# A change to a kernel

A Trainium2 kernel in Tile. Each change is traced through the code before it is run; then its result is given, and at the end why.

## The inputs

From the reference program:

~~~python
D_MODEL = 2048
BATCH = 1
SEQ = 256
DEPTH = 1
CHUNK = 64
SB_HEADS = 8
SB_HEAD_DIM = 128
SB_WIDTH = SB_HEADS * SB_HEAD_DIM
Q_BLOCK = 128
SGU_GROUPS = 8
SGU_GROUP_DIM = 128
SGU_WIDTH = SGU_GROUPS * SGU_GROUP_DIM
SGU_BLOCK = 128
N_BRANCHES = 2
IN_COLS = 3 * SB_WIDTH + 2 * SGU_WIDTH + N_BRANCHES * D_MODEL
N_GROUPS = 4
EXPERTS_PER_GROUP = 8
N_EXPERTS = N_GROUPS * EXPERTS_PER_GROUP
TOP_K_INNER = 2
D_EXPERT = 512
EXPERT_BLOCK = 128
LN_EPS = 1e-5
DEEPNORM_ALPHA = (2.0 * DEPTH) ** 0.25
DEEPNORM_BETA = (8.0 * DEPTH) ** -0.25
kernel_name = "chunk_causal_hybrid_sb_sgu_hmoe_deepnorm"
_drawn_inputs = setup_inputs
def setup_inputs(seed: int = 0) -> dict:
    key = jax.random.key(seed)
    ks = jax.random.split(key, 24)
    f32 = jnp.float32
    d = D_MODEL
    def nrm(k, shape, scale):
        return jax.random.normal(k, shape, f32) * scale
    return {
        "x": nrm(ks[0], (BATCH, SEQ, d), 1.0),
        "c": nrm(ks[1], (BATCH, d), 1.0),
        "w_ada": nrm(ks[2], (DEPTH, d, 6 * d), d ** -0.5),
        "b_ada": nrm(ks[3], (DEPTH, 6 * d), 0.01),
        "w_in": nrm(ks[4], (DEPTH, d, IN_COLS), d ** -0.5),
        "sgu_w": nrm(ks[5], (DEPTH, SGU_GROUPS, SGU_BLOCK, SGU_BLOCK), 0.5 * SGU_BLOCK ** -0.5),
        "sgu_b": 1.0 + nrm(ks[6], (DEPTH, SGU_GROUPS, SGU_BLOCK), 0.02),
        "sgu_ln_g": 1.0 + nrm(ks[7], (DEPTH, SGU_WIDTH), 0.02),
        "sgu_ln_b": nrm(ks[8], (DEPTH, SGU_WIDTH), 0.02),
        "w_proj_a": nrm(ks[9], (DEPTH, SB_WIDTH, d), SB_WIDTH ** -0.5),
        "w_proj_b": nrm(ks[10], (DEPTH, SGU_WIDTH, d), SGU_WIDTH ** -0.5),
        "w_out": nrm(ks[11], (DEPTH, d, d), DEEPNORM_BETA * d ** -0.5),
        "ln1_g": 1.0 + nrm(ks[12], (DEPTH, d), 0.02),
        "ln1_b": nrm(ks[13], (DEPTH, d), 0.02),
        "w_group": nrm(ks[14], (DEPTH, d, N_GROUPS), d ** -0.5),
        "b_group": nrm(ks[15], (DEPTH, N_GROUPS), 0.01),
        "w_router": nrm(ks[16], (DEPTH, d, N_EXPERTS), d ** -0.5),
        "b_router": nrm(ks[17], (DEPTH, N_EXPERTS), 0.01),
        "w_gate": nrm(ks[18], (DEPTH, N_EXPERTS, d, D_EXPERT), d ** -0.5),
        "w_up": nrm(ks[19], (DEPTH, N_EXPERTS, d, D_EXPERT), d ** -0.5),
        "w_down": nrm(ks[20], (DEPTH, N_EXPERTS, D_EXPERT, d), DEEPNORM_BETA * D_EXPERT ** -0.5),
        "ln2_g": 1.0 + nrm(ks[21], (DEPTH, d), 0.02),
        "ln2_b": nrm(ks[22], (DEPTH, d), 0.02),
    }
def setup_inputs(seed=0):
    import zlib
    import numpy as np
    out = dict(_drawn_inputs(seed))
    spreads = {}
    factors = {'b_ada': 4.654,
     'sgu_b': 8.0,
     'sgu_ln_g': 36.078,
     'sgu_ln_b': 36.112,
     'b_group': 64.0,
     'b_router': 19.984,
     'ln2_g': 7.489,
     'ln2_b': 7.803}
    for name, (base, spread) in spreads.items():
        noise = np.random.default_rng([zlib.crc32(name.encode()), seed]).standard_normal(out[name].shape)
        drawn = base * np.exp(spread * noise) if base else spread * noise
        out[name] = __import__('jax').numpy.asarray(drawn.astype(out[name].dtype))
    for name, factor in factors.items():
        out[name] = (out[name] * factor).astype(out[name].dtype)
    return out
~~~

## The kernel

This version passes the check below. Parts that the changes do not touch are left out, as marked.

~~~python
import math
from contextlib import ExitStack
import concourse.bass as bass
import concourse.tile as tile
from concourse import mybir
from concourse._compat import with_exitstack
F32 = mybir.dt.float32
F32R = mybir.dt.float32r
I32 = mybir.dt.int32
AF = mybir.ActivationFunctionType
ALU = mybir.AluOpType
AX = mybir.AxisListType
D = 2048
KT = 16
NT = 2
T = 256
H = 8
G = 8
NE = 32
EPS = 1e-5
ALPHA = 2.0 ** 0.25
FAR = 1000.0
NST = 4
NW = 6
# ... lines 25 to 36 left out
def trunk_kernel(ctx, tc, x, c_t, w_ada1, w_ada2, b_ada, b_adac, w_in, sgu_wt, sgu_b, sgu_ln, w_pr, w_o, w_r, b_r,
                 w_gu, w_down, ln1_c, ln1_g, ln1_b, ln2_g, ln2_b, out):
    nc = tc.nc
    E = mybir.EngineType
    ctx.enter_context(tc.manual_schedule(engines={E.SP, E.Pool}))
    cp = ctx.enter_context(tc.tile_pool(name="consts", bufs=1))
    wk = ctx.enter_context(tc.tile_pool(name="work", bufs=1))
    ps = ctx.enter_context(tc.tile_pool(name="psum", bufs=1, space=bass.MemoryType.PSUM))
    V, S, P, TE = nc.vector, nc.scalar, nc.gpsimd, nc.tensor
    def m8(name, dt=F32):
        return wk.tile([128, D], dt, name=name, tag="m8", bufs=NM8)
    def w8(name, dt=F32):
        return wk.tile([128, D], dt, name=name, tag="w", bufs=NW)
    def k4(name, dt=F32):
        return wk.tile([128, 1024], dt, name=name, tag="k4", bufs=1)
    def k2(name, dt=F32):
        return wk.tile([128, 512], dt, name=name, tag="k2", bufs=4)
    def k1(name, dt=F32):
        return wk.tile([128, 256], dt, name=name, tag="k1", bufs=5)
    def pa(name):
        return ps.tile([128, 512], F32, name=name, tag="pa", bufs=4)
    def pb(name):
        return ps.tile([128, 512], F32, name=name, tag="pb", bufs=4)
    def blocks(t, n=4):
        return [t[:, 512 * i:512 * (i + 1)] for i in range(n)]
    def row_bcast(v):
        return bass.AP(tensor=v.tensor, offset=v.offset, ap=[[0, 128], [1, D]])
    ring = [cp.tile([128, D], F32, name=f"ring{i}") for i in range(NST)]
    at = [0]
    def chunk(src, cond=None):
        t = ring[at[0] % len(ring)]
        at[0] += 1
        dst = t if len(src.shape) == 2 else t.rearrange("p (a b) -> p a b", a=src.shape[1])
        if cond is None:
            nc.sync.dma_start(dst, src)
        else:
            nc.sync.dma_start(dst, src, cond=cond)
        return t
    cact = cp.tile([128, KT], F32, name="cact")
    S.dma_start(cact, c_t)
    bcol = cp.tile([128, 6 * KT], F32, name="bcol")
    S.dma_start(bcol, b_adac)
    brc = cp.tile([36, 1], F32, name="brc")
    S.dma_start(brc, b_r)
    lnc = cp.tile([128, 2, G], F32, name="lnc")
    S.dma_start(lnc, sgu_ln)
    wr = cp.tile([128, KT, 36], F32, name="wr")
    S.dma_start(wr, w_r)
    l1c = cp.tile([128, 3, KT], F32, name="l1c")
    S.dma_start(l1c[:, 0:2], ln1_c)
    ones = cp.tile([128, 128], F32, name="ones")
    V.memset(ones, 1.0)
    V.memset(l1c[:, 2:3], 1.0)
    before = cp.tile([128, 128], F32, name="before")
    P.affine_select(before, ones, [[1, 128]], ALU.is_gt, 0.0, base=0, channel_multiplier=-1)
    notbefore = cp.tile([128, 128], F32, name="notbefore")
    V.tensor_scalar(notbefore, before, -1.0, 1.0, op0=ALU.mult, op1=ALU.add)
    ident = cp.tile([128, 128], F32, name="ident")
    P.affine_select(ident, ones, [[1, 128]], ALU.is_equal, 0.0, base=0, channel_multiplier=-1)
    quart = cp.tile([128, 1], F32, name="quart")
    V.memset(quart, 0.0)
    for r in range(4):
        V.memset(quart[32 * r:32 * r + 1], 1.0)
    eps = cp.tile([128, 1], F32, name="eps")
    V.memset(eps, EPS)
    desc = cp.tile([128, 8], F32, name="desc")
    P.iota(desc, pattern=[[-1, 8]], base=8, channel_multiplier=0, allow_small_or_imprecise_dtypes=True)
    slotc = cp.tile([128, 11], F32, name="slotc")
    V.memset(slotc, -1.0)
    for r in range(4):
        P.iota(slotc[32 * r:32 * r + 32, 0:1], pattern=[[0, 1]], base=0, channel_multiplier=1,
               allow_small_or_imprecise_dtypes=True)
    for h in range(2):
        P.iota(slotc[64 * h:64 * h + 64, 1 + h:9:2], pattern=[[64, 4]], base=32, channel_multiplier=1,
# ... lines 111 to 116 stand in the diff
    V.tensor_scalar(bcol[:, 4 * KT:5 * KT], bcol[:, 4 * KT:5 * KT], 1.0, None, op0=ALU.add)
    def stats(parts, name):
        st = wk.tile([128, 4, 6], F32, name=f"st_{name}", tag="st", bufs=4)
        for i, p in enumerate(parts):
            V.bn_stats(st[:, i], p)
        return moments(st, len(parts), name)
    def moments(st, n, name):
        mv = wk.tile([128, 4], F32, name=f"mv_{name}", tag="mv", bufs=4)
        V.bn_aggr(mv[:, 0:2], st[:, :n])
        S.activation(mv[:, 3:4], mv[:, 1:2], AF.Sqrt, bias=eps)
        V.reciprocal(mv[:, 2:3], mv[:, 3:4])
        return mv
    nT = [m8(f"nT{i}") for i in range(2)]
    def turn_x():
        X = []
        for n in range(NT):
            t = m8(f"x{n}")
            nc.sync.dma_start(t, x[n * 128:(n + 1) * 128])
            X.append(t)
        for n in range(NT):
            mv = stats(blocks(X[n]), f"x{n}")
            V.tensor_scalar(X[n], X[n], mv[:, 0:1], mv[:, 2:3], op0=ALU.subtract, op1=ALU.mult)
        for kp in range(8):
            pt = pb(f"pt{kp}")
            for k in range(2):
                for n in range(NT):
                    TE.transpose(pt[:, k * 256 + n * 128:k * 256 + (n + 1) * 128],
                                 X[n][:, (2 * kp + k) * 128:(2 * kp + k + 1) * 128], ident)
            S.copy(nT[kp // 4][:, (kp % 4) * 512:(kp % 4 + 1) * 512], pt)
    def split(w):
        wh, wl = w8("wh", F32R), w8("wl", F32R)
        S.copy(wh, w)
        V.tensor_sub(wl, w, wh)
        return wh, wl
    def split_out(dh, dl, src):
        S.copy(dh, src)
        V.tensor_sub(dl, src, dh)
    def mm3(acc, lh, ll, rh, rl, first, last):
        TE.matmul(acc, lh, rh, start=first, stop=False)
        TE.matmul(acc, lh, rl, start=False, stop=False)
        TE.matmul(acc, ll, rh, start=False, stop=last)
    big = wk.tile([128, KT * SLOTS], F32R, name="hT", tag="big", bufs=1)
    hh, hl = big[:, :2 * D], big[:, 2 * D:4 * D]
    def hT(part, kt, c0=0, c1=256):
        return part[:, kt * 256 + c0:kt * 256 + c1]
    w_at = [0]
    def in_chunk():
        i = w_at[0]
        w_at[0] += 1
        return split(chunk(w_in[i]))
    def row_part(accs, parts, kts, w, c0, first, last):
        wh, wl = parts
        for k, kt in enumerate(kts):
            s = slice(k * w + c0, k * w + c0 + 512)
            for n in range(NT):
                mm3(accs[n], hT(hh, kt, n * 128, n * 128 + 128), hT(hl, kt, n * 128, n * 128 + 128),
                    wh[:, s], wl[:, s], first and k == 0, last and kt == kts[-1])
    def col_part(accs, parts, kts, w, c0):
        wh, wl = parts
        for t in range(4):
            for k, kt in enumerate(kts):
                s = slice(k * w + c0 + t * 128, k * w + c0 + (t + 1) * 128)
                mm3(accs[t // 2][:, (t % 2) * 256:(t % 2 + 1) * 256], wh[:, s], wl[:, s], hT(hh, kt), hT(hl, kt),
                    k == 0, kt == kts[-1])
    def col_tile(name, parts=None):
        wh, wl = parts or in_chunk()
        acc = pa(name)[:, :256]
        for kt in range(KT):
            s = slice(kt * 128, (kt + 1) * 128)
            mm3(acc, wh[:, s], wl[:, s], hT(hh, kt), hT(hl, kt), kt == 0, kt == KT - 1)
        return acc
    cols = {n: cp.tile([128, KT], F32, name=n) for n in ("sh1", "sc1", "sh2", "sc2")}
    def ada_part(v, src, k0, wd):
        pg = pb(f"pg{v}")
        comp = k2(f"comp{v}")[:, :wd]
        for i, a in enumerate(src):
            w = chunk(a)
            for k in range(D // wd):
                kt = D // wd * i + k
                col, ws = csg[:, kt:kt + 1], w[:, wd * k:wd * (k + 1)]
                if v == 1:
                    j = kt % 4
                    TE.matmul(pg[32 * j:32 * j + 32, :wd], col.to_broadcast([128, 32]), ws, start=kt < 4, stop=kt >= 12)
                elif kt == 0:
                    V.tensor_scalar(comp, ws, col, None, op0=ALU.mult)
                else:
                    V.scalar_tensor_tensor(comp, ws, col, comp, op0=ALU.mult, op1=ALU.add)
            if i < len(src) - 1:
                yield
        nb = wd // 128
        if v == 1:
            S.copy(comp, pg[:, :wd])
            pg = pb("pcols")
        for b in range(nb):
            TE.matmul(pg[:, b:b + 1], comp[:, b * 128:(b + 1) * 128], quart if v == 1 else ones[:, 0:1],
                      start=True, stop=True)
        V.tensor_add(cols["sc1" if v == 1 else "sh1"][:, k0:k0 + nb], pg[:, 0:nb],
                     bcol[:, v * KT + k0:v * KT + k0 + nb])
# ... lines 215 to 223 left out
    sva = [[pa(f"sv{g}{n}") for n in range(NT)] for g in range(2)]
    def park(dst, acc, first):
        if first:
            S.copy(dst, acc)
        else:
            V.tensor_add(dst, dst, acc)
    def in_stage(kts):
        w = D // len(kts)
        first, last = kts[0] == 0, kts[-1] == KT - 1
# ... lines 233 to 236 left out
        for dst in (None, sut, qT, kT_, vtv):
            for g in range(2):
                c0 = g * 512 % w
# ... lines 240 to 253 left out
    gate1, gate2 = [None], [None]
# ... lines 255 to 293 left out
    def grow(extra):
        nonlocal ring
        r = at[0] % len(ring)
        ring = ring[r:] + ring[:r] + extra
        at[0] = 0
    def shrink(gone):
        nonlocal ring
        r = at[0] % len(ring)
        ring = [t for t in ring[r:] + ring[:r] if not any(t is g for g in gone)]
        at[0] = 0
# ... lines 304 to 308 left out
    for kts, ahead, pace in (((0, 1), ada_half(1), PACE0), ((2, 3), ada_stage(1), PACE2),
                             (range(4, 8), ada_stage(2), PACE1), (range(8, 12), ada_stage(3), PACE3)):
# ... lines 311 to 317 left out
    nc.sync.dma_start(bsg, bass.AP(tensor=sgu_b.tensor, offset=sgu_b.offset, ap=[[0, 128], [1, 1024]]))
    last = in_stage(range(12, 16))
# ... lines 320 to 338 left out
    for n in range(NT):
        mv = stats(blocks(svv[:, n], 2), f"sv{n}")
# ... lines 341 to 408 left out
    heads.enter_context(tc.manual_schedule(engines={E.PE, E.Activation, E.DVE}))
# ... lines 410 to 413 left out
    for b in range(4):
# ... lines 415 to 424 left out
        S.copy(kept[2 * b + 1], acc)
# ... lines 426 to 435 left out
    def mT(part, kt, c0=0, c1=256):
        return part[kt // 8][:, (kt % 8) * 256 + c0:(kt % 8) * 256 + c1]
    for i in range(KT):
# ... lines 439 to 446 left out
        wh, wl = split(chunk(w_pr[i]))
        for b, (oh, ol, sg) in enumerate(((oah, oal, sa), (obh, obl, sb))):
            acc = pa(f"pr{i}{b}")[:, :256]
            for k in range(8):
                s = slice((b * 8 + k) * 128, (b * 8 + k + 1) * 128)
                t = slice(k * 256, (k + 1) * 256)
                mm3(acc, wh[:, s], wl[:, s], oh[:, t], ol[:, t], k == 0, k == 7)
            V.tensor_mul(sg, sg, acc)
        P.tensor_add(sa, sa, sb)
        split_out(mT(mh, i), mT(ml, i), sa)
        ada_step(ADAM[i])
    big = wk.tile([128, KT * SLOTS], F32, name="tl", tag="big", bufs=1)
    t_ = [big[:, n * D:(n + 1) * D] for n in range(NT)]
    l1g, l1b = big[:, 2 * D:3 * D], big[:, 3 * D:4 * D]
    for n in range(NT):
        S.dma_start(t_[n], x[n * 128:(n + 1) * 128])
    S.dma_start(l1g, row_bcast(ln1_g))
    S.dma_start(l1b, row_bcast(ln1_b))
    g1 = m8("g1")
    for j in range(4):
        pe = pb("pe")
        TE.matmul(pe, ident[32 * j:32 * j + 32, 32 * j:32 * j + 1].to_broadcast([32, 128]),
                  gate1[0][32 * j:32 * j + 32, :], start=True, stop=True)
        S.copy(g1[:, j * 512:(j + 1) * 512], pe)
    dummy = cp.tile([128, 1], F32, name="dummy")
    st1 = [wk.tile([128, 4, 6], F32, name=f"st_t{n}", tag="st", bufs=4) for n in range(NT)]
    def residual(g, n, acc):
        s = slice(g * 512, (g + 1) * 512)
        y = k2("yt")
        V.tensor_mul(y, acc, g1[:, s])
        V.scalar_tensor_tensor(t_[n][:, s], t_[n][:, s], ALPHA, y, op0=ALU.mult, op1=ALU.add)
        V.bn_stats(st1[n][:, g], t_[n][:, s])
    plT = pb("plT")[:36, :256]
    def turn(kp):
        pt = pb(f"ptr{kp}")
        for k in range(2):
            for n in range(NT):
                TE.transpose(pt[:, k * 256 + n * 128:k * 256 + (n + 1) * 128],
                             t_[n][:, (2 * kp + k) * 128:(2 * kp + k + 1) * 128], ident)
        tT = k2("tT")
        S.copy(tT, pt)
        return tT
    def route(kp, tT):
        for k in range(2):
            kt = 2 * kp + k
            TE.matmul(plT, wr[:, kt], tT[:, k * 256:(k + 1) * 256], start=kt == 0, stop=kt == KT - 1)
    c4 = cp.tile([36, 4], F32, name="c4")
    rowc = cp.tile([128, 4, 36], F32, name="rowc")
    def fold_shift():
        pr0 = pb("pr0")
        for kt in range(KT):
            TE.matmul(pr0[:36, 0:1], wr[:, kt], cols["sh2"][:, kt:kt + 1], start=kt == 0, stop=kt == KT - 1)
        V.tensor_add(c4[:, 3:4], pr0[:36, 0:1], brc)
        V.tensor_mul(wr, wr, cols["sc2"][:, :, None].to_broadcast([128, KT, 36]))
    def fold_scale():
        pr1 = pb("pr1")
        for kt in range(KT):
            TE.matmul(pr1[:36, 0:3], wr[:, kt], l1c[:, :, kt], start=kt == 0, stop=kt == KT - 1)
        V.tensor_copy(c4[:, 0:3], pr1[:36, 0:3])
        V.tensor_mul(wr, wr, l1c[:, 1, :, None].to_broadcast([128, KT, 36]))
    def fold_rows():
        prc = pb("prc")
        for i in range(4):
            TE.transpose(prc[:, i * 64:i * 64 + 36], c4[:, i:i + 1].to_broadcast([36, 128]), ident[:36, :36])
        V.tensor_copy(rowc, prc[:, :256].rearrange("p (i e) -> p i e", i=4)[:, :, :36])
    for g in range(4):
        accs = [pa(f"y{g}{n}") for n in range(NT)]
        for q in range(4):
            wh, wl = split(chunk(w_o[g * 4 + q]))
            for n in range(NT):
                for k in range(4):
                    kt = 4 * q + k
                    s = slice(k * 512, (k + 1) * 512)
# ... lines 520 to 522 left out
            if g < 2 and q in (1, 3):
                (fold_shift, fold_scale, fold_rows, int)[2 * g + q // 2]()
        if g < 3:
            for n in range(NT):
                residual(g, n, accs[n])
        if g == 2:
            S.activation(dummy, st1[1][:, 2, 0:1], AF.Sqrt, bias=eps, scale=0.0)
        if g > 0:
            for kp in (2 * g - 2, 2 * g - 1):
                route(kp, turn(kp))
    ctx.enter_context(tc.manual_schedule(engines={E.PE, E.Activation, E.DVE}))
    xa = [w8(f"xa{n}") for n in range(NT)]
    nh = [m8(f"nh{n}", F32R) for n in range(NT)]
    nl = [m8(f"nl{n}", F32R) for n in range(NT)]
    nst = at[0] % NST
    ring = ring[nst:] + ring[:nst]
    ring += [w8(f"ringw{i}") for i in range(4)] + [m8(f"ringm{i}") for i in range(4)]
# ... lines 540 to 554 stand in the diff
        c = wk.tile([128, 8], F32, name=f"sc{n}", tag=f"sc{n}")
        V.scalar_tensor_tensor(xa[n], xa[n], mv[:, 2:3], l1b, op0=ALU.mult, op1=ALU.add, accum_out=c[:, 0:1])
        V.tensor_scalar(c[:, 1:2], c[:, 0:1], -1.0 / D, None, op0=ALU.mult)
        V.scalar_tensor_tensor(c[:, 6:7], mv[:, 0:1], -1.0, mv[:, 2:3], op0=ALU.mult, op1=ALU.mult)
        sc[n] = (mv, c)
    def norm_b(n):
        c = sc[n][1]
        S.activation(nh[n], xa[n], AF.Square, bias=c[:, 1:2], accum_out=c[:, 2:3])
        S.activation(c[:, 3:4], c[:, 2:3], AF.Sqrt, bias=eps, scale=1.0 / D)
    def norm_c(n):
        mv, c = sc[n]
        V.reciprocal(c[:, 4:5], c[:, 3:4])
        V.tensor_mul(c[:, 5:6], c[:, 1:2], c[:, 4:5])
    def normed(n, dst):
        c = sc[n][1]
        S.activation(dst, xa[n], AF.Identity, bias=c[:, 5:6], scale=c[:, 4:5])
    def part(n):
        mv, c = sc[n]
        V.scalar_tensor_tensor(tmp[:, n], rowc[:, 1], c[:, 6:7], rowc[:, 0], op0=ALU.mult, op1=ALU.add)
        V.scalar_tensor_tensor(tmp[:, n], rowc[:, 2], c[:, 1:2], tmp[:, n], op0=ALU.mult, op1=ALU.add)
        V.scalar_tensor_tensor(lg[:, n], pl[:, n * 64:n * 64 + 36], mv[:, 2:3], tmp[:, n], op0=ALU.mult, op1=ALU.add)
    def rt(shape, name):
        return wk.tile([128] + shape, F32, name=name, tag=name)
    lg = rt([NT, 36], "lg")
    pp = rt([2, NT, NE], "pp")
    rw = rt([2, NT, NE], "rw")
    tmp = pp.rearrange("p a n e -> p (a n e)")[:, :NT * 36].rearrange("p (n e) -> p n e", n=NT)
    residual(3, 0, accs[0])
    mvs = [moments(st1[0], 4, "t0")]
    residual(3, 1, accs[1])
    mvs.append(moments(st1[1], 4, "t1"))
# ... lines 586 to 591 left out
    S.copy(lT[:36], plT)
    pl = pb("pl")
    for n in range(NT):
        TE.transpose(pl[:, n * 64:n * 64 + 36], lT[:36, n * 128:(n + 1) * 128], ident[:36, :36])
    ioslot = k2("ioslot")
    P.iota(ioslot, pattern=[[1, 512]], base=0, channel_multiplier=0, allow_small_or_imprecise_dtypes=True)
# ... lines 598 to 603 left out
    c = sc[0][1]
    V.tensor_scalar(t_[0], xa[0], c[:, 1:2], c[:, 4:5], op0=ALU.add, op1=ALU.mult)
# ... lines 606 to 609 left out
    for n in range(NT):
        P.tensor_sub(nl[n], t_[n], nh[n])
    for n in range(NT):
        V.scalar_tensor_tensor(lg[:, n], lg[:, n], sc[n][1][:, 4:5], rowc[:, 3], op0=ALU.mult, op1=ALU.add)
    eh = rt([3, NE], "eh")
    V.memset(eh[:, 2:3], 0.0)
    def first_max(vals, w, name):
        m = rt([NT, 1], name + "m")
        V.tensor_reduce(m, vals, axis=AX.X, op=ALU.max)
        oh = rt([NT, w], name + "o")
        V.tensor_tensor(oh, vals, m.to_broadcast([128, NT, w]), op=ALU.is_equal)
        V.tensor_mul(oh, oh, desc[:, None, :w].to_broadcast([128, NT, w]))
        f = rt([NT, 1], name + "f")
        V.tensor_reduce(f, oh, axis=AX.X, op=ALU.max)
        V.tensor_tensor(oh, oh, f.to_broadcast([128, NT, w]), op=ALU.is_equal)
# ... lines 625 to 627 left out
    gob = go[:, :, :, None].to_broadcast([128, NT, 4, 8])
    el = rw[:, 0].rearrange("p n (g e) -> p n g e", g=4)
    V.tensor_mul(el, lg[:, :, 4:36].rearrange("p n (g e) -> p n g e", g=4), gob)
    ig = rt([NT, 8], "ig")
    V.tensor_reduce(ig, el.rearrange("p n g e -> p n e g"), axis=AX.X, op=ALU.add)
    m1, o1 = first_max(ig, 8, "e1")
    ig2 = rt([NT, 8], "ig2")
    V.scalar_tensor_tensor(ig2, o1, -1e30, ig, op0=ALU.mult, op1=ALU.add)
    m2, o2 = first_max(ig2, 8, "e2")
    ee = rt([2, NT, NE], "ee")
    for k, o in ((0, o1), (1, o2)):
        V.tensor_tensor(ee[:, k].rearrange("p n (g e) -> p n g e", g=4), gob,
                        o[:, :, None, :].to_broadcast([128, NT, 4, 8]), op=ALU.mult)
    V.tensor_add(eh[:, 0:2], ee[:, 0], ee[:, 1])
    pcn = pb("pcn")[:NE, :128]
    for n in range(NT):
        TE.matmul(pcn, eh[:, n], ones, start=n == 0, stop=n == NT - 1)
    cntT = k1("cntT")[:NE, :128]
    V.tensor_copy(cntT, pcn)
    pk = pb("pk")
    TE.matmul(pk[:, :96], before, eh.rearrange("p a e -> p (a e)"), start=True, stop=False, skip_group_check=True)
    TE.matmul(pk[:, 32:64], ones, eh[:, 0], start=False, stop=False, skip_group_check=True)
    TE.matmul(pk[:, :96], cntT, before[:NE, None, :NE].to_broadcast([NE, 3, NE]), start=False, stop=True,
              skip_group_check=True)
    for n in range(NT):
        TE.matmul(pk[:, 96:128], ones, eh[:, n], start=n == 0, stop=n == NT - 1, skip_group_check=True)
    ge = rt([NT, 4], "ge")
    V.tensor_tensor(ge, gl, gm.to_broadcast([128, NT, 4]), op=ALU.subtract)
    S.activation(ge, ge, AF.Exp)
    w2 = rt([NT, 1], "w2")
    V.tensor_sub(w2, m2, m1)
    S.activation(w2, w2, AF.Exp)
    for n in range(NT):
        S.activation(xa[n], xa[n], AF.Copy, scale=ALPHA)
    pos = pk[:, :64].rearrange("p (n e) -> p n e", n=NT)
    for k in range(2):
        V.tensor_mul(pp[:, k], ee[:, k], pos)
    p2 = rt([2, NT], "p2")
    V.tensor_reduce(p2, pp, axis=AX.X, op=ALU.add)
    hot = k4("hot", F32R)
    for n in range(NT):
        ht = k2("ht")
# ... lines 670 to 684 stand in the diff
        pg = pb("pgat")
        s = slice(kt * 128, (kt + 1) * 128)
        for n in range(NT):
            TE.matmul(pg, nh[n][:, s], hot[:, n * 512:(n + 1) * 512], start=n == 0, stop=False)
            TE.matmul(pg, nl[n][:, s], hot[:, n * 512:(n + 1) * 512], start=False, stop=n == NT - 1)
        if kt % 2:
            V.tensor_scalar(xs[:, kt, :512], pg, cols["sc2"][:, kt:kt + 1], cols["sh2"][:, kt:kt + 1], op0=ALU.mult,
                            op1=ALU.add)
# ... lines 693 to 698 stand in the diff
        V.tensor_reduce(pg_, ge, axis=AX.X, op=ALU.add)
        V.reciprocal(pg_, pg_)
        w1 = rt([NT, 1], "w1")
        V.tensor_scalar(w1, w2, 1.0, None, op0=ALU.add)
        V.reciprocal(w1, w1)
        V.tensor_mul(w1, w1, pg_)
        V.tensor_mul(w2, w2, w1)
        V.tensor_mul(pp[:, 0], ee[:, 0], w1.to_broadcast([128, NT, NE]))
        V.tensor_mul(pp[:, 1], ee[:, 1], w2.to_broadcast([128, NT, NE]))
        V.tensor_add(rw[:, 1], pp[:, 0], pp[:, 1])
        far = rt([NT, NE], "far")
        V.tensor_scalar(far, eh[:, 0:2], -FAR, FAR, op0=ALU.mult, op1=ALU.add)
        V.tensor_tensor(far, far, first[:, None, :].to_broadcast([128, NT, NE]), op=ALU.subtract)
        V.tensor_tensor(rw[:, 0], pos, far, op=ALU.add)
    def weights_turned():
        prt = pb("prt")
# ... lines 715 to 721 stand in the diff
    ring[8:8] = [m8(f"ringl{i}") for i in range(2)]
    at[0] = 0
    def gate2_halves():
        for b in range(2):
            for h in range(2):
                j = 2 * b + h
                for r in range(2):
                    S.copy(g64[64 * h + 32 * r:64 * h + 32 * r + 32, b], gate2[0][32 * j:32 * j + 32, :])
    P.memset(y4, 0.0)
    xw = k4("xw").rearrange("p (k s) -> p k s", k=KT)
    def slot_rows(psl, col, sl=None):
        sl = k1("sl") if sl is None else sl
        V.tensor_scalar(sl, psl[:, :256], slotc[:, col:col + 1], None, op0=ALU.is_equal)
        V.tensor_mul(sl, sl, psl[:, 256:])
        return sl
    def add_rows(sl, y, done=None):
        for n in range(NT):
            for j in range(4):
                po = pb("po")
                TE.matmul(po, sl(j)[:, n * 128:(n + 1) * 128], y(j), start=True, stop=True)
                s = xa[n][:, 512 * j:512 * (j + 1)]
# ... lines 743 to 749 stand in the diff
            pn = pa("pgun")
        for c in range(8):
            w = gu[c].rearrange("p (k a f) -> p k a f", k=2, a=2)
            if before_c:
                before_c(c)
            for k in range(2):
                kt = 2 * c + k
                st, sp = kt == 0, kt == KT - 1
                if narrow:
                    for j in range(4):
                        TE.matmul(pn[32 * j:32 * j + 32, :256].rearrange("p (a f) -> p a f", a=2), narrow[0][:, kt],
                                  w[:, k, :, 128 * j:128 * (j + 1)], start=st, stop=sp)
                if wide:
                    for j in range(2):
                        TE.matmul(pw[64 * j:64 * j + 64, :].rearrange("p (a f) -> p a f", a=2), xw[:, kt],
                                  w[:, k, :, 256 * j:256 * (j + 1)], start=st, stop=sp)
        def act(p, w):
            sg, hb, hbT = [own[0][:, 256 * i:256 * (i + 1)] for i in range(3)] if own else \
                (k1("sg"), k1("hb"), k1("hbT"))
            S.activation(sg[:, :w], p[:, :w], AF.Silu)
            V.tensor_mul(hb[:, :w], sg[:, :w], p[:, w:2 * w])
            pt = pa("ptr")
            for i in range(w // 128):
                TE.transpose(pt[:, i * 128:(i + 1) * 128], hb[:, i * 128:(i + 1) * 128], ident)
            S.copy(hbT[:, :w], pt[:, :w])
# ... lines 775 to 798 stand in the diff
                             gate2[0][32 * n:32 * n + 32, :])
        if wide:
            ys = []
            for b in range(2):
                y = own[1][:, 512 * b:512 * (b + 1)] if own else k2("yw")
                V.tensor_mul(y, pdw[b], g64[:, b])
                ys.append(y)
# ... lines 806 to 821 stand in the diff
        if rep == 128:
            lhs = lhs.to_broadcast([32, 128])
        else:
            t = k1("selt")[:32, :128]
            V.tensor_copy(t.rearrange("p (e s) -> p e s", s=rep), lhs[:, :, None].to_broadcast([32, c1 - c0, rep]))
            lhs = t
        TE.matmul(psl, lhs, rwT[:32], start=True, stop=True)
        return psl
    def rows0(c):
        if c == 0:
            gather(0)
            gather(1)
        if c < 7:
            gather(2 * c + 2)
            gather(2 * c + 3)
        if c == 2:
            weights()
# ... lines 839 to 845 stand in the diff
            V.tensor_copy(xw, xs[:, :, bass.ds(f + off, 64)])
            expert(t[:8], t[8:], None, (rows, 1 + 2 * i), own=own)
        with tc.If(vm > 96):
            v0 = nc.values_load(cnt[:1, 0:1], min_val=0, max_val=T)
            with tc.If(v0 > 32):
                for t, src in zip(r, sources(0)):
                    nc.sync.dma_start(t, src)
                rest(0, r, lambda: sel_rows(0, 1, 128), 0)
            with tc.For_i(0, NE, 1) as e:
                ve = nc.values_load(cnt[:1, bass.ds(e, 1)], min_val=0, max_val=T)
                with tc.If(ve > 96):
                    for t, src in zip(r, sources(bass.ds(e, 1))):
                        nc.sync.dma_start(t, src.rearrange("a p c -> (a p) c"))
                    rc = wk.tile([128, 2, NT], F32, name="rc", tag="rc")
                    V.tensor_copy(rc, rw[:, :, :, bass.ds(e, 1)].rearrange("p a n e -> p a (n e)"))
                    def rows():
                        psl = pb("pslf")
                        for n in range(NT):
                            for a in range(2):
                                TE.transpose(psl[:, a * 256 + n * 128:a * 256 + (n + 1) * 128],
                                             rc[:, a, n:n + 1].to_broadcast([128, 128]), ident)
                        return psl
                    rest(e, r, rows, 1)
                    with tc.If(ve > 160):
# ... lines 870 to 960 stand in the diff
        return np.asarray(i[name])
    w = a("w_in")[0]
    def turned(c0, n):
        return w[:, c0:c0 + n * 128].reshape(16, 128, n, 128).transpose(2, 1, 0, 3).reshape(n, 128, 2048)
    def rows(m, c0, n):
        return m[:, c0:c0 + n * 512].reshape(4, 4, 128, n, 512).transpose(3, 0, 2, 1, 4).reshape(n * 4, 128, 2048)
    ga, gb = turned(5120, 16), turned(7168, 16)
    begin = np.stack([w[:512, c:c + 1024].reshape(2, 2, 128, 1024).transpose(0, 2, 1, 3)
                      for c in (4096, 3072, 0, 1024, 2048)], 1)
    first = np.stack([rows(w, c, 1) for c in (4096, 4608, 3072, 3584, 0, 512, 1024, 1536, 2048, 2560)], 1)[1:]
    w_in = np.concatenate([begin.reshape(10, 128, 2048), first.reshape(30, 128, 2048), np.stack([ga, gb], 1).reshape(32, 128, 2048)])
    pr = np.stack([a("w_proj_a")[0], a("w_proj_b")[0]])
    pr = pr.reshape(2, 8, 128, 16, 128).transpose(3, 2, 0, 1, 4).reshape(16, 128, 2048)
    w_r = np.concatenate([a("w_group")[0], a("w_router")[0]], 1).reshape(16, 128, 36).transpose(1, 0, 2)
    gu = np.stack([a("w_gate")[0], a("w_up")[0]], 2)
    gu = gu.reshape(32, 8, 2, 128, 2, 512).transpose(0, 1, 3, 2, 4, 5).reshape(32, 8, 128, 2048)
    wa = a("w_ada")[0]
# ... lines 978 to 981 left out
    arrays = dict(
        x=a("x")[0], c_t=a("c")[0].reshape(16, 128).T, w_ada1=wa1, w_ada2=wa2, b_ada=a("b_ada")[0],
        b_adac=a("b_ada")[0].reshape(96, 128).T, w_in=w_in,
# ... lines 985 to 987 left out
        b_r=np.concatenate([a("b_group")[0], a("b_router")[0]])[:, None], w_gu=gu, w_down=a("w_down")[0],
        ln1_c=np.stack([a("ln1_b")[0].reshape(16, 128), a("ln1_g")[0].reshape(16, 128)]).transpose(2, 0, 1),
        ln1_g=a("ln1_g")[0], ln1_b=a("ln1_b")[0], ln2_g=a("ln2_g")[0], ln2_b=a("ln2_b")[0])
# ... lines 991 to 1003 left out
~~~

## The check

Each version is built for the chip and then run in the instruction-level simulator with its race detector on. The run must end, and the outputs must be finite and agree with the reference within bounds. A version can fail by a data race, a semaphore race, a deadlock, NaN or inf, wrong values, a read of memory that it has not written, or a refusal by the build. The simulator fills memory that was never written with NaN and refuses most reads of bytes that still belong to an earlier tile. Tile gives a tile its slot at its first write; tiles of one tag take their slots in the order in which the code first writes them, while other ready work may be reordered; a deadlock over slots is found when the kernel is built.

## Change 1, to the kernel above

~~~diff
--- before.py
+++ after.py
@@ -111,6 +111,17 @@
                allow_small_or_imprecise_dtypes=True)
         P.iota(slotc[64 * h:64 * h + 64, 9 + h:10 + h], pattern=[[0, 1]], base=0, channel_multiplier=1,
                allow_small_or_imprecise_dtypes=True)
+    place = cp.tile([32, NE], F32, name="place")
+    V.memset(place[:, 0:1], NE - 1.0)
+    for c0, c1, st, base in ((1, 17, 2, 8), (2, 18, 2, 0), (17, 32, 1, 16)):
+        P.iota(place[:, c0:c1:st], pattern=[[1, (c1 - c0) // st]], base=base, channel_multiplier=0,
+               allow_small_or_imprecise_dtypes=True)
+    erow = cp.tile([32, NE], F32, name="erow")
+    P.iota(erow, pattern=[[1, NE]], base=0, channel_multiplier=0, allow_small_or_imprecise_dtypes=True)
+    ecol = cp.tile([32, 2], F32, name="ecol")
+    P.iota(ecol, pattern=[[0, 2]], base=0, channel_multiplier=1, allow_small_or_imprecise_dtypes=True)
+    V.memset(erow[:, 0:1], 1e6)
+    V.memset(ecol[0:1, 1:2], 1e6)
     csg = cp.tile([128, KT], F32, name="csg")
     S.activation(csg, cact, AF.Silu)
     V.tensor_scalar(bcol[:, KT:2 * KT], bcol[:, KT:2 * KT], 1.0, None, op0=ALU.add)
@@ -540,15 +551,15 @@
     at[0] = 0
     def sources(e):
         return [w_gu[e, c] for c in range(8)] + [w_down[e, j * 128:(j + 1) * 128] for j in range(4)]
-    def load(e, cond=None, new=(), ending=False):
-        src = sources(e)
-        if ending:
-            src[8:] = [w_down[e].rearrange("(j p) c -> p j c", p=128)[:, :, 512 * n:512 * (n + 1)] for n in range(4)]
+    def load(src, cond=None, new=()):
         t = [chunk(a, None if c in new else cond) for c, a in enumerate(src)]
         return t[:8], t[8:]
-    def some(e):
-        return nc.sync.value_load(cnt[:1, e:e + 1], min_val=0, max_val=T) > 0
-    first_weights = load(0)
+    def some(i):
+        return nc.sync.value_load(cnt[:1, CS + i:CS + i + 1], min_val=0, max_val=T) > 0
+    def load_place(i):
+        e = nc.sync.value_load(cnt[:1, ES + i:ES + i + 1], min_val=0, max_val=NE - 1)
+        return load([a.rearrange("a p c -> (a p) c") for a in sources(bass.ds(e, 1))], some(i), (8, 9) if i == 1 else ())
+    first_weights = load(sources(0))
     sc = [None, None]
     def norm_a(n, mv):
         V.scalar_tensor_tensor(xa[n], t_[n], mv[:, 0:1], l1g, op0=ALU.subtract, op1=ALU.mult)
@@ -670,15 +681,30 @@
         V.tensor_scalar(ht, ioslot, p2[:, 0, n:n + 1], None, op0=ALU.is_equal)
         V.scalar_tensor_tensor(hot[:, n * 512:(n + 1) * 512], ioslot, p2[:, 1, n:n + 1], ht, op0=ALU.is_equal,
                                op1=ALU.add)
-    cnt = cp.tile([128, 2 * NE + 1], I32, name="cnt")
+    cnt = cp.tile([128, 5 * NE + 1], I32, name="cnt")
+    CS, FS, ES = 2 * NE + 1, 3 * NE + 1, 4 * NE + 1
     V.tensor_copy(cnt[:, :NE], pk[:, 96:128])
-    V.tensor_copy(cnt[:, NE + 1:], pk[:, 64:96])
+    V.tensor_copy(cnt[:, NE + 1:CS], pk[:, 64:96])
     first = rt([NE], "first")
     V.tensor_copy(first, pk[:, 64:96])
     mc = rt([1], "mc")
     V.tensor_reduce(mc, pk[:, 96:128], axis=AX.X, op=ALU.max)
     V.scalar_tensor_tensor(mc, pk[:, 96:97], 64.0, mc, op0=ALU.add, op1=ALU.max)
     V.tensor_copy(cnt[:, NE:NE + 1], mc)
+    kr, kc = bcol[:32, :NE], bcol[:32, NE:NE + 4]
+    srt = notbefore[:32].rearrange("p (a e) -> p a e", a=4)
+    V.scalar_tensor_tensor(kr, pk[:NE, 96:128], float(NE), erow, op0=ALU.mult, op1=ALU.subtract)
+    V.scalar_tensor_tensor(kc[:, 0:1], cntT[:, 0:1], float(NE), ecol[:, 1:2], op0=ALU.mult, op1=ALU.subtract)
+    V.tensor_tensor(srt[:, 0], pk[:NE, 64:96], ident[:NE, :NE], op=ALU.mult)
+    V.tensor_scalar(kr, kr, kc[:, 0:1], None, op0=ALU.is_gt)
+    V.tensor_reduce(kc[:, 2:3], srt[:, 0], axis=AX.X, op=ALU.add)
+    V.tensor_reduce(kc[:, 1:2], kr, axis=AX.X, op=ALU.add)
+    for j, v in ((1, kc[:, 2:3]), (0, cntT[:, 0:1]), (2, ecol[:, 0:1])):
+        V.tensor_scalar(srt[:, j], place, kc[:, 1:2], v, op0=ALU.is_equal, op1=ALU.mult)
+    V.tensor_scalar(srt[:, 3], place, kc[:, 1:2], None, op0=ALU.is_equal)
+    psrt = pb("psrt")
+    TE.matmul(psrt[:, :96], ones[:NE], srt[:, 0:3].rearrange("p a e -> p (a e)"), start=True, stop=True)
+    V.tensor_copy(cnt[:, CS:], psrt[:, :96])
     xs = wk.tile([128, KT, SLOTS], F32, name="xs", tag="big", bufs=1)
     P.memset(xs[:, :, 512:], 0.0)
     def gather(kt):
@@ -693,6 +719,7 @@
         else:
             S.activation(xs[:, kt, :512], pg, AF.Identity, bias=cols["sh2"][:, kt:kt + 1],
                          scale=cols["sc2"][:, kt:kt + 1])
+    rwe = k2("rwe")
     rwT = k2("rwT")
     def weights():
         pg_ = rt([NT, 1], "pgrp")
@@ -715,7 +742,10 @@
         for a in range(2):
             for n in range(NT):
                 TE.transpose(prt[:32, a * 256 + n * 128:a * 256 + (n + 1) * 128], rw[:, a, n], ident)
-        V.tensor_copy(rwT[:32], prt[:32, :])
+        V.tensor_copy(rwe[:32], prt[:32, :])
+        pro = pb("pro")
+        TE.matmul(pro[:32], srt[:, 3], rwe[:32], start=True, stop=True)
+        V.tensor_copy(rwT[:32], pro[:32, :])
     misc, y4 = m8("misc"), m8("y4")
     g64 = misc[:, :1024].rearrange("p (b c) -> p b c", b=2)
     xnb = [misc[:, 1024 + 512 * i:1536 + 512 * i].rearrange("p (k s) -> p k s", k=KT) for i in range(2)]
@@ -743,7 +773,7 @@
                 V.tensor_add(s, s, po)
                 if done:
                     done(n, j, s)
-    def expert(gu, dn, narrow=None, wide=None, before_c=None, own=None, ending=None):
+    def expert(gu, dn, narrow=None, wide=None, before_c=None, own=None):
         if wide:
             pw = pa("pguw")
         if narrow:
@@ -775,24 +805,21 @@
             return hbT
         if narrow:
             hn = act(pn, 128)
-            if not ending:
-                pdn = pa("pdn")
+            pdn = pa("pdn")
         if wide:
             hw = act(pw, 256)
             pdw = [pa(f"pdw{b}") for b in range(2)]
-        if ending:
-            S.activation(dummy, eps, AF.Sqrt)
         def down(j, n):
-            return dn[n][:, 512 * j:512 * (j + 1)] if ending else dn[j][:, 512 * n:512 * (n + 1)]
+            return dn[j][:, 512 * n:512 * (n + 1)]
         for j in range(4):
-            if narrow and not ending:
+            if narrow:
                 for n in range(4):
                     TE.matmul(pdn[32 * n:32 * n + 32, :], hn[:, 32 * j:32 * j + 32], down(j, n), start=j == 0, stop=j == 3)
             if wide:
                 l = hw[:, (j % 2) * 128 + 64 * (j // 2):(j % 2) * 128 + 64 * (j // 2) + 64]
                 for n in range(4):
                     TE.matmul(pdw[n // 2][64 * (n % 2):64 * (n % 2) + 64, :], l, down(j, n), start=j == 0, stop=j == 3)
-        if narrow and not ending:
+        if narrow:
             el = narrow[1]
             for n in range(4):
                 V.tensor_mul(y4[32 * el:32 * el + 32, 512 * n:512 * (n + 1)], pdn[32 * n:32 * n + 32, :],
@@ -806,16 +833,6 @@
             psl = wide[0]()
             sl = [slot_rows(psl, wide[1] + h, own and own[0][:, 1024 + 256 * h:1280 + 256 * h]) for h in range(2)]
             add_rows(lambda j: sl[j % 2], lambda j: ys[j // 2])
-        if ending:
-            for n in range(5):
-                if n < 4:
-                    pdn = pa("pdn")
-                    for j in range(4):
-                        TE.matmul(pdn[32 * j:32 * j + 32, :], hn[:, 32 * j:32 * j + 32], down(j, n), start=True,
-                                  stop=True)
-                    ending[0](n, pdn)
-                if n > 0:
-                    ending[1](n - 1)
     def sel_rows(c0, c1, rep):
         psl = pb("psl")
         lhs = ident[:32, c0:c1]
@@ -839,7 +856,7 @@
         if c == 5:
             weights_turned()
     def leftovers(vm):
-        r, own = ring[1:], [ring[0], g2]
+        r, own = ring[2:], ring[:2]
         def rest(e, t, rows, i):
             off = 32 + 64 * i
             f = nc.vector.value_load(cnt[:1, bass.ds(e + NE + 1, 1)], min_val=0, max_val=512 - off - 1)
@@ -870,91 +887,89 @@
                         rest(e, r, rows, 2)
                         with tc.If(ve > 224):
                             rest(e, r, rows, 3)
-            for t, v in zip(l2, (ln2_g, ln2_b)):
-                nc.sync.dma_start(t, row_bcast(v))
             for n in range(NT):
                 for b in range(4):
-                    V.bn_stats(st2[n][:, b], xa[n][:, 512 * b:512 * (b + 1)])
+                    s = xa[n][:, 512 * b:512 * (b + 1)]
+                    V.tensor_reduce(s12[:, 0, n, b:b + 1], s, axis=AX.X, op=ALU.add)
+                    squares(n, b, s)
     expert(*first_weights, (xs[:, :, :32], 0), before_c=rows0)
     gate2_halves()
-    order = list(range(NE))
-    order[30:] = [31, 30]
-    last = order[-1]
-    st2 = [wk.tile([128, 4, 6], F32, name=f"st_o{n}", tag="st", bufs=4) for n in range(NT)]
-    def end_rows(b, py):
-        c = slice(512 * b, 512 * (b + 1))
-        V.tensor_mul(y4[:, c], py, g2[:, c])
-    def end_sums(b):
-        c = slice(512 * b, 512 * (b + 1))
+    l2r = wr.rearrange("p k e -> p (k e)")[:8, :512]
+    S.dma_start(l2r[0:4], ln2_g.rearrange("(r c) -> r c", r=4))
+    S.dma_start(l2r[4:8], ln2_b.rearrange("(r c) -> r c", r=4))
+    s12 = bcol[:, 40:56].rearrange("p (a n b) -> p a n b", a=2, n=NT)
+    nsh = bcol[:, 56:58]
+    for n in range(NT):
+        V.tensor_scalar(nsh[:, n:n + 1], sc[n][1][:, 1:2], ALPHA, None, op0=ALU.mult)
+    def squares(n, b, s):
+        S.activation(k2("sq"), s, AF.Square, bias=nsh[:, n:n + 1], accum_out=s12[:, 1, n, b:b + 1])
+    def add_four(q):
+        sl = slot_rows(sel_rows(4 * q, 4 * q + 4, 32), 0)
         for n in range(NT):
-            po = pb("po")
-            TE.matmul(po, sl_last[:, n * 128:(n + 1) * 128], y4[:, c], start=True, stop=True)
-            V.tensor_add(xa[n][:, c], xa[n][:, c], po)
-            V.bn_stats(st2[n][:, b], xa[n][:, c])
-    for i, e in enumerate(order):
-        q, el = e // 4, e % 4
-        if i > 0:
-            if i == NE - 3:
-                r = at[0] % len(ring)
-                ring = ring[r:] + ring[:r]
-                g2 = ring.pop(0)
-                at[0] = 0
-                for j in range(4):
-                    for r in range(4):
-                        S.copy(g2[32 * r:32 * r + 32, 512 * j:512 * (j + 1)], gate2[0][32 * j:32 * j + 32, :])
-            if i == NE - 1:
-                vm = nc.values_load(cnt[:1, NE:NE + 1], min_val=0, max_val=T + 64)
-            cond = ahead if i > 1 else some(e)
-            if i < NE - 1:
-                ahead = some(order[i + 1])
-            gu, dn = load(e, cond, (8, 9) if i == 1 else (), e == last)
-            f = nc.gpsimd.value_load(cnt[:1, NE + 1 + e:NE + 2 + e], min_val=0, max_val=512)
-            P.tensor_copy(xnb[i % 2], xs[:, :, bass.ds(f, 32)])
-            narrow = (xnb[i % 2], el)
-            v = nc.values_load(cnt[:1, e:e + 1], engines=(E.PE, E.Activation, E.DVE), min_val=0, max_val=T)
-            def rows_from(r):
-                f = nc.vector.value_load(cnt[:1, NE + 1 + e:NE + 2 + e], min_val=0, max_val=512 - r - 1)
-                V.tensor_copy(xw, xs[:, :, bass.ds(f + r, 64)])
-            def its_rows():
-                return sel_rows(e, e + 1, 128)
-            if e == last:
-                with tc.If(v > 32) as many:
-                    rows_from(32)
-                    expert(gu, dn, narrow, (its_rows, 1), ending=(end_rows, end_sums))
-                with many.Else():
-                    expert(gu, dn, narrow, ending=(end_rows, end_sums))
-            else:
-                with tc.If(v > 32) as many:
-                    with tc.If(v > 64) as most:
-                        rows_from(32)
-                        expert(gu, dn, narrow, (its_rows, 1))
-                    with most.Else():
-                        rows_from(0)
-                        V.memset(y4[32 * el:32 * el + 32], 0.0)
-                        expert(gu, dn, None, (its_rows, 9))
-                with many.Else():
-                    with tc.If(v > 0):
-                        expert(gu, dn, narrow)
-        if i % 4 == 3 and i < NE - 1 or i == NE - 2:
-            sl = slot_rows(sel_rows(4 * q, 4 * q + 4, 32), 0)
-            if i == NE - 2:
-                V.memset(sl[32 * (last % 4):32 * (last % 4) + 32], 0.0)
-                sl_last = slot_rows(sel_rows(last, last + 1, 128), 0)
-            add_rows(lambda j: sl, lambda j: y4[:, 512 * j:512 * (j + 1)])
-    cut = 1408
-    l2 = [chunk(row_bcast(ln2_g)), chunk(row_bcast(ln2_b))]
+            for b in range(4):
+                po = pb("po")
+                s = xa[n][:, 512 * b:512 * (b + 1)]
+                TE.matmul(po, sl[:, n * 128:(n + 1) * 128], y4[:, 512 * b:512 * (b + 1)], start=True, stop=True)
+                V.scalar_tensor_tensor(s, po, 1.0, s, op0=ALU.mult, op1=ALU.add, accum_out=s12[:, 0, n, b:b + 1])
+                squares(n, b, s)
+    for i in range(1, NE):
+        q, el = i // 4, i % 4
+        gu, dn = load_place(i)
+        f = nc.gpsimd.value_load(cnt[:1, FS + i:FS + i + 1], min_val=0, max_val=512)
+        P.tensor_copy(xnb[i % 2], xs[:, :, bass.ds(f, 32)])
+        narrow = (xnb[i % 2], el)
+        v = nc.values_load(cnt[:1, CS + i:CS + i + 1], engines=(E.PE, E.Activation, E.DVE), min_val=0, max_val=T)
+        if el == 0:
+            vq = v
+        def rows_from(r):
+            f = nc.vector.value_load(cnt[:1, FS + i:FS + i + 1], min_val=0, max_val=512 - r - 1)
+            V.tensor_copy(xw, xs[:, :, bass.ds(f + r, 64)])
+        def its_rows():
+            return sel_rows(i, i + 1, 128)
+        with tc.If(v > 32) as many:
+            with tc.If(v > 64) as most:
+                rows_from(32)
+                expert(gu, dn, narrow, (its_rows, 1))
+            with most.Else():
+                rows_from(0)
+                V.memset(y4[32 * el:32 * el + 32], 0.0)
+                expert(gu, dn, None, (its_rows, 9))
+        with many.Else():
+            with tc.If(v > 0):
+                expert(gu, dn, narrow)
+        if i == 3:
+            add_four(0)
+        elif el == 3:
+            with tc.If(vq > 0):
+                add_four(q)
+    vm = nc.values_load(cnt[:1, NE:NE + 1], min_val=0, max_val=T + 64)
+    S.activation(dummy, eps, AF.Sqrt)
     leftovers(vm)
-    mv = [moments(st2[n], 4, f"o{n}") for n in range(NT)]
-    for n in range(NT):
-        V.scalar_tensor_tensor(mv[n][:, 3:4], mv[n][:, 0:1], -1.0, mv[n][:, 2:3], op0=ALU.mult, op1=ALU.mult)
-    for n in range(NT):
-        for en, c0, c1 in ((V, 0, cut // 2), (P, cut, D), (V, cut // 2, cut)):
-            t = xa[n][:, c0:c1]
-            S.activation(t, t, AF.Identity, bias=mv[n][:, 3:4], scale=mv[n][:, 2:3])
-            en.tensor_mul(t, t, l2[0][:, c0:c1])
-            en.tensor_add(t, t, l2[1][:, c0:c1])
-        for c0, c1 in ((0, cut // 2), (cut // 2, cut), (cut, D)):
-            nc.sync.dma_start(out[n * 128:(n + 1) * 128, c0:c1], xa[n][:, c0:c1])
+    def l2_rows(pool, r):
+        p = [pool("l2") for b in range(4)]
+        for b in range(4):
+            TE.matmul(p[b], ident[:8, r + b:r + b + 1].to_broadcast([8, 128]), l2r, start=True, stop=True)
+        return p
+    l2g = l2_rows(pa, 0)
+    l2b = l2_rows(pb, 4)
+    m12 = bcol[:, 58:62].rearrange("p (a n) -> p a n", a=2)
+    V.tensor_reduce(m12, s12, axis=AX.X, op=ALU.add)
+    mv = bcol[:, 64:72].rearrange("p (a n) -> p a n", a=4)
+    V.scalar_tensor_tensor(mv[:, 1], m12[:, 0], 1.0 / D, nsh, op0=ALU.mult, op1=ALU.add)
+    V.tensor_scalar(mv[:, 0], m12[:, 0], 1.0 / D, None, op0=ALU.mult)
+    V.tensor_mul(mv[:, 1], mv[:, 1], mv[:, 1])
+    V.scalar_tensor_tensor(mv[:, 2], m12[:, 1], 1.0 / D, mv[:, 1], op0=ALU.mult, op1=ALU.subtract)
+    S.activation(mv[:, 3], mv[:, 2], AF.Sqrt, bias=eps)
+    for n in range(NT):
+        for b in range(4):
+            t = xa[n][:, 512 * b:512 * (b + 1)]
+            V.scalar_tensor_tensor(t, t, mv[:, 0, n:n + 1], l2g[b], op0=ALU.subtract, op1=ALU.mult)
+            if n == 0 and b == 0:
+                V.reciprocal(mv[:, 3], mv[:, 3])
+            V.scalar_tensor_tensor(t, t, mv[:, 3, n:n + 1], l2b[b], op0=ALU.mult, op1=ALU.add)
+            if b % 2:
+                nc.sync.dma_start(out[n * 128:(n + 1) * 128, 512 * b - 512:512 * (b + 1)],
+                                  xa[n][:, 512 * b - 512:512 * (b + 1)])
 def _lay(i):
     import numpy as np
     def a(name):
~~~

### Trace

1. Hunks.
- a: new consts `place`, `erow` [32,32] and `ecol` [32,2], by iota and memset.
- b: `load` takes sources; `load_place` reads `cnt` at `ES`, `CS`.
- c: `cnt` grows to 161 int32; the sort uses `bcol[:32,:36]` and `notbefore[:32]`; new pb tile `psrt`.
- d: k2 tile `rwe`; pb tile `pro` permutes `rwT`.
- e: `ending` paths leave `expert`.
- f: `leftovers` uses `ring[2:]`, `ring[:2]`; `bn_stats` becomes sums in `s12`.
- g: `l2r` in `wr`, `s12`/`nsh` in `bcol`, k2 tile `sq`, `add_four` under `tc.If(vq > 0)`, the final norm with four pa and four pb tiles.

2. `place`. Counts must match the slices.
- `1:17:2` has 8 columns, pattern (17-1)//2 = 8, values 8..15.
- `2:18:2` is columns 2..16, values 0..7.
- `17:32` has 15 columns, values 16..30; column 0 holds 31.
All 32 columns are written and each rank appears once. Places 4, 8, 12, 16 hold ranks 1, 3, 5, 7; places 20, 24, 28 hold 19, 23, 27.

3. Ranks. `kr[p,e] = 32*cnt[e] - erow[e]` and `kc[p,0] = 32*cnt[p] - ecol[p,1]`; `cntT[:,0]` is expert p's count from `pcn`. Keys are distinct since indices are below 32. Expert 0 gets -1e6 on both sides, so it has rank 31 and place 0, matching `load(sources(0))` and `xs[:, :, :32]`. `is_gt` summed gives ranks 0..30 by falling count. Each instruction takes one PSUM input. The diagonal of `pk[:32,64:96]` gives `first[p]`. The j loop reads `kc[:,2:3]`, already reduced from `srt[:,0]`, before j=0 overwrites it. Both pointer scalars are fp32 at partition 0. `psrt[:, :96]` then holds count, first, expert by place, and `cnt[:, 65:161]` is 96 wide: CS=65, FS=97, ES=129 fit that order.

4. Is the scratch free? `bcol` is read in `ada_part` for `sh1`/`sc1`, long before routing, and its reads for `sh2`/`sc2` lie in left-out lines; `wr` is last read by `route`, before `S.copy(lT[:36], plT)`. Readers of `notbefore` lie in left-out lines. All three are consts tiles, so access tracking orders the overwrites. `l2r` is 8×512 of a 576-wide row, fully written by two DMAs. Column ranges 0:36, 40:56, 56:58, 58:62, 64:72 are disjoint.

5. Permutation. `matmul(pro[:32], srt[:,3], rwe[:32])` gives `pro[i,:] = rwe[expert at place i,:]`, one 512-column bank. The selector is one-hot, so values such as FAR offsets pass through for `is_equal`. Static `sel_rows(i, …)` now index places; the fallback `sel_rows(0,1,128)` still means expert 0, and the `For_i` reads `rw` and `cnt[:NE]` by expert, both unchanged.

6. Does skipping `add_four(q)` lose rows? It needs `vq == 0` to imply four empty places.
- q=1: places 4..7 hold ranks 1, 10, 2, 11; the leader is largest.
- q=4: ranks 7, 16, 17, 18.
- q=7: ranks 27..30.
The leader always has the highest count, so an empty leader means an empty group. Places 1..3 (ranks 8, 0, 9) go with the unconditional `add_four(0)`. Empty places in a live group leave stale finite `y4`, from `P.memset(y4, 0.0)` or an earlier expert, and their `sl` rows are zero through FAR and zero weights.

7. Statistics. `add_four(0)` writes all 16 columns of `s12`. Every later change of `xa` must be followed by a refresh. Wide paths call `add_rows` inside an expert with count above 32, so its leader is non-empty and that group's `add_four` runs afterwards. `leftovers` recomputes both halves inside `vm > 96`. Whether `accum_out` starts afresh: `norm_a` and `norm_b` alternate the same forms over n=0,1 and read each result as a plain row sum, which only holds if each starts anew. With s = x + nsh, `mv[:,2]` = E[s²] − (mean + nsh)² = var(x). The output is (x−mean)·g·rstd + b; `reciprocal` runs once, before its first use, covering both n.

8. Ring and conditional loads. The ring holds 4+4+4+2 = 14 tiles. Expert 0 took the first 12; after `ring[8:8]` and `at[0] = 0`, place 1's chunks 8, 9 land on `ringl0/1`, and `(8, 9) if i == 1` makes these first writes unconditional. Chunks 10, 11 go to old `ringm0/1`, already written. Skipped loads happen only when the count is 0, where no branch reads them. Formerly `g2` was popped, leaving 13 and `ring[1:]` = 12; now `ring[2:]` = 12, matching 12 sources, with `own` two whole tiles. The `l2` chunks that needed a reload are gone. SP's `value_load` of ES waits on the `cnt` copy, which does not depend on later SP work.

9. k2 slots, four in all. Order of first writes: `ioslot`, two `ht`, then in `rows0` `rwe`, then `rwT`. `rwe` dies at the `pro` matmul; `rwT` stays. A wide expert holds two `yw`: three live. `squares` adds one `sq` at a time beside `rwT`. Inside `leftovers`, `own` supplies `y`, and `sq` is written and never read within the `If`, as `yw` is allocated within the expert branches. No count exceeds four.

10. pb slots. During `rows0`, `pk` is live until `weights` at c=2, with `pgat` cycling. At c=5 `prt` is released by the `rwe` copy, `pro` by the `rwT` copy; at most `prt`, `pro` and two `pgat`. `psrt` is freed by one copy while `pk` lives. At the end `l2g` takes four pa and `l2b` four pb; `pk`, `pl`, `plT`, `psl`, `po` have no readers left, so eight banks suffice, each a `start=True` matmul with K=8 from partition 0. Only DVE reads them, one PSUM tensor per instruction.

11. PSUM sharing. New `pk` reads are DVE, after its last matmul; the Trainium skill, "PSUM — Partial Sum Buffer", forbids two engines on one bank at once, and no other engine touches it then.

12. Queues. For their data, the `l2r` DMAs on ACT wait only on `route` matmuls, finished earlier. `squares` on ACT waits on the DVE add, and the next DVE write of that block comes in a later group or after the last one. `c[:,1:2]` for `nsh` lives in its own `sc{n}` tag. The removed `ahead` prefetch carried no data dependency. Registers: `vq` lives across four trips, with `v`, on PE, ACT, DVE; `tc.If(vq > 0)` contains only those engines' work (`sel_rows` with rep 32 uses V and TE).

13. Space. New consts are about 128+128+8 bytes per partition plus 384 for `cnt`; `st2` goes. The total cannot be formed.

14. Weighing. No fault is certain. What remains is SBUF headroom and the dynamic `w_gu`/`w_down` index joined with `cond`, both builder matters that the printed lines do not settle. The riskiest new access is the read of `s12` after skipped groups, closed by `if i == 3: add_four(0)` and by the rank order at places 4q. The forecast is a pass.

Verdict before the run: it passes the check (chance of passing: 77 in 100).

### Result

The version deadlocked.

~~~text
DeadlockException: Deadlock detected!
Tile sq_10019 (needed by I-10008, BassTileConditionalBlock from kernel.py::943) is waiting for a slot of tag 'k2' of pool 'work' (bufs=4); only 2 of that tag's slots are held (by comp5_5548, rwT_6536), but this control-flow block can't start until as many are free as its body uses.
If the tiles on a line above must be live at the same time, raise bufs= for their tag or give some of them another tag.
  line 1015, in kernel: with tile.TileContext(nc) as tc:
~~~

## Trying a fix

Line 943, counted from the last hunk's header, is `with tc.If(vq > 0):`. Its body, `add_four(q)`, calls `squares` eight times, and each call makes a new `k2("sq")`. The message says that the block starts only when as many k2 slots are free as its body uses. Of four, `comp5_5548` (likely `gate2[0]`, which every narrow expert reads) and `rwT_6536` are held until late, so two remain; eight tiles in turn likely spread over more than two. Step 9 omitted `comp5` and counted one `sq`. `k2("sq")` set it off. A repair needs scratch off k2. Holding one k2 tile would leave one slot for a wide expert's two `yw`. The tag pb has the width, and existing conditional bodies already cycle `psl` and `po` there.

~~~diff
--- before.py
+++ after.py
@@ -903,5 +903,5 @@
         V.tensor_scalar(nsh[:, n:n + 1], sc[n][1][:, 1:2], ALPHA, None, op0=ALU.mult)
     def squares(n, b, s):
-        S.activation(k2("sq"), s, AF.Square, bias=nsh[:, n:n + 1], accum_out=s12[:, 1, n, b:b + 1])
+        S.activation(pb("sq"), s, AF.Square, bias=nsh[:, n:n + 1], accum_out=s12[:, 1, n, b:b + 1])
     def add_four(q):
         sl = slot_rows(sel_rows(4 * q, 4 * q + 4, 32), 0)
~~~

No conditional `sq` needs k2 any more; both callers are changed, and the wide experts' two `yw` still fit. Before these blocks `pk`, `prt` and `pro` have had their last reads, so even a body using all four pb slots can start. No SBUF is added; the scratch is fp32, one bank wide, and never read. Remaining risks are an accumulating ScalarE write into PSUM, and races or wrong values that the deadlock hid. A pass is likelier than not. Chance of passing: 77 in 100.

The patched version passed the check.

The build ended and the run agreed with the reference, so the shortage at the group adds is cured; the patched version was not run on a chip. The squares are still computed. Their scratch now takes turns with `psl` and `po` in the four pb slots. The message names only the block at line 943, and no run tested alone the call in `leftovers`, so a fault there too is not shown. Nor must the scratch leave k2: the message also offers a higher `bufs` for the tag, which was not tried. That `comp5` is `gate2[0]` rests on left-out lines, as the cause's "likely" says.

## Why change 1 failed

The message gives the rule: a control-flow block starts only when as many slots of a tag are free as its body uses. Tiles that the block or later work still reads cannot make room for it. In the passing kernel the group add ran outside any `If`, and its statistics took no k2 tile. The wide branch's two `yw` fitted in what was left.

On a chip. The build stops while the instructions are being ordered, so no program exists and nothing reaches a chip.

The trace in hindsight. Step 9 went wrong: "`squares` adds one `sq` at a time beside `rwT`" and "No count exceeds four." It counted slots as if the code were straight-line, where one slot can serve each tile in turn. It closed the conditional case by analogy, "as `yw` is allocated within the expert branches", and looked only at `leftovers`, not at `tc.If(vq > 0)`.

The printed loops of `add_four` set eight allocations against the two of a wide expert, and `rwT` cannot be released first because the block reads it. That difference should have stayed open as a build risk.

"three live" leaves out `comp5`, which the message shows held; with it a wide expert holds four of four. No printed call shows that allocation, but the experts visibly read `gate2[0]`, and its tag should have been marked as unknown. Step 14's list of what remains omitted slots in conditional blocks.

To carry over. When a change allocates pool tiles inside a `tc.If` body, count the body's allocations of that tag, loops unrolled, against the slots left by tiles that live across the block. More allocations than `bufs` is not itself the fault: in the patched version the block takes seventeen pb tiles (`psl`, eight `po` and eight `sq`) with `bufs=4` and builds. The risk lies in slots of the tag that stay held across the block. Include long-lived tiles whose tag is not visible, and do not assume that the body needs only one slot at a time.
